# A change to a kernel

A Trainium2 kernel in Tile. Each change is traced through the code before it is run; then its result is given, and at the end why.

## The inputs

From the reference program:

~~~python
D_MODEL = 2048
BATCH = 1
SEQ = 1024
DEPTH = 1
GRID_W = 64
PLE_DIM = 256
D_ATTN = 1024
N_HEADS = 8
N_KV_HEADS = 2
HEAD_DIM = D_ATTN // N_HEADS
ROPE_THETA = 10000.0
Q_BLOCK = 128
D_SSM = 1024
SSM_GROUP = 16
N_SSM_GROUPS = D_SSM // SSM_GROUP
SSM_STATE = 64
DT_MIN = 0.001
DT_MAX = 0.1
D_MIX = D_ATTN + D_SSM
D_KV = N_KV_HEADS * HEAD_DIM
IN_SPLITS = (D_ATTN, D_KV, D_KV, D_ATTN, D_SSM, D_SSM)
D_IN = sum(IN_SPLITS)
EPS = 1e-6
kernel_name = "hybrid_gqa_axialrope_bis5_block"
~~~

The reference program's inputs, by name, type and shape:

~~~text
x: float32 [1, 1024, 2048]
p: float32 [1, 1, 1024, 256]
norm_mix: float32 [1, 2048]
w_in: float32 [1, 2048, 4608]
q_norm: float32 [1, 128]
k_norm: float32 [1, 128]
ssm_a_re: float32 [1, 2, 64, 64]
ssm_a_im: float32 [1, 2, 64, 64]
ssm_log_dt: float32 [1, 2, 64]
ssm_b_re: float32 [1, 2, 64, 64, 16]
ssm_b_im: float32 [1, 2, 64, 64, 16]
ssm_c_re: float32 [1, 2, 64, 16, 64]
ssm_c_im: float32 [1, 2, 64, 16, 64]
ssm_d: float32 [1, 1024]
w_glu: float32 [1, 1024, 2048]
b_glu: float32 [1, 2048]
w_out: float32 [1, 2048, 2048]
norm_ple: float32 [1, 2048]
w_ple_gate: float32 [1, 2048, 2048]
w_ple_proj: float32 [1, 256, 2048]
norm_final: float32 [2048]
~~~

## The kernel

This version passes the check below. Parts that the changes do not touch are left out, as marked.

~~~python
import math
from contextlib import ExitStack
import concourse.bass as bass
import concourse.tile as tile
from concourse import mybir
from concourse.masks import make_identity
from concourse._compat import with_exitstack
F32 = mybir.dt.float32
F32R = mybir.dt.float32r
I32 = mybir.dt.int32
ALU = mybir.AluOpType
AF = mybir.ActivationFunctionType
AX = mybir.AxisListType
SEQ = 1024
DM = 2048
KD = 16
HD = 128
NH = 8
NKV = 2
REP = NH // NKV
NG = 64
T = 8
C = 128
EPS = 1e-6
MAGIC = 12582912.0
# ... lines 26 to 30 left out
NPRM = 57
P_ER, P_EI, P_WR, P_WI, P_WN, P_RC, P_RS, P_CR, P_CI, P_RHO = 0, 8, 16, 24, 32, 40, 47, 54, 55, 56
class Lazy:
    def __init__(self, make):
        self.make, self.t = make, None
    def get(self):
        if self.t is None:
            self.t = self.make()
        return self.t
    def __getitem__(self, idx):
        return Lazy(lambda: self.get()[idx])
def ssm_params(nc, pool, are, aim, ldt, sgn, prm):
    ops = []
    def g(a):
        return a.get() if isinstance(a, Lazy) else a
    def new(dt=F32):
        return Lazy(lambda: pool.tile([128, NG], dt, name="sp", tag="sp", bufs=28))
    def pair():
        return Lazy(lambda: pool.tile([128, 2, NG], F32, name="sq", tag="sq", bufs=10))
    def tt(a, b, op, out=None, eng=nc.vector):
        out = new() if out is None else out
        ops.append(lambda: eng.tensor_tensor(g(out), g(a), g(b), op))
        return out
    def mul(a, b, out=None):
        return tt(a, b, ALU.mult, out)
    def ts(a, s1, op0, s2=None, op1=None, out=None):
        out = new() if out is None else out
        if s2 is None:
            ops.append(lambda: nc.vector.tensor_scalar(g(out), g(a), s1, None, op0))
        else:
            ops.append(lambda: nc.vector.tensor_scalar(g(out), g(a), s1, s2, op0, op1))
        return out
    def stt(a, s, b, op0, op1, out=None):
        out = new() if out is None else out
        ops.append(lambda: nc.vector.scalar_tensor_tensor(g(out), g(a), s, g(b), op0, op1))
        return out
    def rnd(a):
        return ts(ts(a, MAGIC, ALU.add), -MAGIC, ALU.add)
    def horner(x, coefs):
        acc = ts(x, coefs[-1], ALU.mult)
        for c in coefs[-2::-1]:
            acc = stt(acc, c, x, ALU.add, ALU.mult)
        return acc
    def pow2(n):
        t = ts(n, 127.0, ALU.add, 8388608.0, ALU.mult)
        i = new(I32)
        ops.append(lambda: nc.vector.tensor_copy(g(i), g(t)))
        return Lazy(lambda: g(i).bitcast(F32))
    def exp_parts(x):
        n = rnd(ts(x, 1.0 / math.log(2.0), ALU.mult))
        r = stt(n, -LN2_HI, x, ALU.mult, ALU.add)
        r = stt(n, -LN2_LO, r, ALU.mult, ALU.add)
        p = horner(r, [1.0 / math.factorial(k) for k in range(1, 9)])
        n1 = ts(n, -126.0, ALU.max, 127.0, ALU.min)
        n2 = ts(tt(n, n1, ALU.subtract), -126.0, ALU.max, 127.0, ALU.min)
        return p, pow2(n1), pow2(n2)
    def both(a):
        return Lazy(lambda: g(a)[:, None, :].to_broadcast((128, 2, NG)))
    def cmul(a, b, eng=nc.vector):
        t1 = tt(a, both(b[:, 0]), ALU.mult, pair(), eng)
        t2 = tt(a, both(b[:, 1]), ALU.mult, pair(), eng)
        out = pair()
        tt(t1[:, 0], t2[:, 1], ALU.subtract, out[:, 0], eng)
        tt(t1[:, 1], t2[:, 0], ALU.add, out[:, 1], eng)
        return out
    def col(j):
        return prm[:, :, j]
    def cols(part, j, step):
        return prm[part, :, j : j + step + 1 : step].rearrange("p g r -> p r g")
    def copy(out, a, eng=nc.vector):
        ops.append(lambda: eng.tensor_copy(g(out), g(a)))
    x = ts(ldt, -250.0, ALU.max, 150.0, ALU.min)
    p, f1, f2 = exp_parts(x)
# ... lines 104 to 114 left out
    r = stt(k, -PI3, r, ALU.mult, ALU.add)
    half = ts(k, 0.5, ALU.mult)
    d = tt(half, rnd(half), ALU.subtract)
    sg1 = stt(d, -8.0, d, ALU.mult, ALU.mult)
    sg = ts(sg1, 1.0, ALU.add)
# ... lines 120 to 124 left out
    cm1 = tt(mul(cm, sg), sg1, ALU.add)
    cs = ts(cm1, 1.0, ALU.add, out=u[:, 0])
    ph = u
    for _ in range(3):
# ... lines 129 to 134 left out
    ts(ph[:, 1], -1.0, ALU.mult, out=conj[:, 1])
    pl = nc.gpsimd
    for j in range(7):
        copy(cols(slice(0, 128), P_RC + j, P_RS - P_RC), rot, pl)
        if j < 6:
            rot = cmul(rot, rot, pl)
    lam = pair()
    l1 = tt(mul(em1, cs), cm1, ALU.add)
    li = mul(rho, sn, lam[:, 1])
    mul(rho, cs, lam[:, 0])
    den = tt(mul(lre, lre), mul(aim, aim), ALU.add)
    rden = new()
    ops.append(lambda: nc.vector.reciprocal(g(rden), g(den)))
    mul(tt(mul(l1, lre), mul(li, aim), ALU.add), rden, col(P_CR))
    mul(tt(mul(li, lre), mul(l1, aim), ALU.subtract), rden, col(P_CI))
# ... lines 150 to 152 left out
    e0 = pair()
    ops.append(lambda: nc.vector.memset(g(e0[:, 0]), 1.0))
    ops.append(lambda: nc.vector.memset(g(e0[:, 1]), 0.0))
    e = e0
    fw, bw = slice(0, 64), slice(64, 128)
    for n in range(T + 1):
        if n < T:
# ... lines 160 to 166 left out
        if n < T:
            e = cmul(e, lam) if n else lam
    return ops
class Kernel:
    NBIG = 33
    BUFS = {
        "W": 2, "tab": 1, "E": 1, "WT": 1, "r1": 1, "r2": 1, "vr": 1, "z": 1,
        "tz": 2, "tq": 2, "zz": 1, "t4": 1,
    }
    XRAW = ("tz", "tq", "zz", "t4")
    CYCLE = ("W", "W", "tab", "E", "WT", "r1", "r2", "vr", "z")
    W_DMA, W_SPLIT = 4, 2
    SSM_PERIOD = 13
    def __init__(self, ctx, tc, ins, out):
        self.tc, self.nc, self.ctx = tc, tc.nc, ctx
        self.i, self.out = ins, out
        def pool(name, **kw):
            return ctx.enter_context(tc.tile_pool(name=name, **kw))
# ... lines 185 to 187 left out
        self.sm = pool("sm", bufs=1)
# ... lines 189 to 192 left out
    def bg(self, gen):
        self.bgs.append(gen)
    def tick(self):
        for g in list(self.bgs):
            try:
                next(g)
            except StopIteration:
                self.bgs.remove(g)
    def drain(self):
        while self.bgs:
            self.tick()
    def b4(self, name, shape=(128, SEQ), dt=F32):
        return self.big.tile(list(shape), dt, name=name, tag="big")
    def t2k(self, tag, shape=(128, 512), dt=F32):
        pool = self.sm if tag in self.XRAW else self.sp
        return pool.tile(list(shape), dt, name=tag, tag=tag, bufs=self.BUFS[tag])
    def cyc(self, tags=CYCLE):
        self.ncyc += 1
        return self.t2k(tags[(self.ncyc - 1) % len(tags)])
    def psA(self, name):
        return self.ps.tile([128, SEQ], F32, name=name, tag="A", bufs=2)
    def psC(self, name, shape=(128, 512)):
        return self.ps.tile(list(shape), F32, name=name, tag="C", bufs=4)
    @staticmethod
    def half(h):
        return slice(512 * h, 512 * h + 512)
    def split(self, H, L, src, scale=None):
        nc = self.nc
        if scale is None:
            nc.scalar.copy(H, src)
            nc.vector.tensor_tensor(L, src, H.bitcast(F32), ALU.subtract)
        else:
            nc.scalar.activation(H, src, AF.Copy, scale=scale)
            nc.vector.scalar_tensor_tensor(L, src, scale, H.bitcast(F32), ALU.mult, ALU.subtract)
    def split_pool(self, H, L, src):
        nc = self.nc
        nc.gpsimd.tensor_copy(H, src)
        nc.gpsimd.tensor_tensor(L, src, H.bitcast(F32), ALU.subtract)
    def rsqrt(self, ss, n, out):
        nc = self.nc
        m = ss.shape[-1]
        w = self.t2k("tq", (128, 3, NH * T))
        v, r, t = w[:, 0, :m], w[:, 1, :m], w[:, 2, :m]
        nc.vector.tensor_scalar(v, ss, 1.0 / n, EPS, ALU.mult, ALU.add)
        nc.scalar.activation(r, v, AF.Sqrt)
        nc.vector.reciprocal(r, r)
        nc.vector.tensor_tensor(t, r, r, ALU.mult)
        nc.vector.tensor_tensor(t, t, v, ALU.mult)
        nc.vector.tensor_scalar(t, t, -0.5, 1.5, ALU.mult, ALU.add)
        nc.vector.tensor_tensor(out, r, t, ALU.mult)
    def colsum(self, sqs, more=None):
        pc = self.psC("cs")
        for i, sq in enumerate(sqs):
            for b in range(4):
                c, s = 4 * i + b, slice(128 * b, 128 * b + 128)
                self.nc.tensor.matmul(
                    pc[:, c : c + 1], sq[:, s], self.ones[:, 0:1], start=True, stop=more is None
                )
                if more is not None:
                    self.nc.tensor.matmul(pc[:, c : c + 1], more[i][:, s], self.ones[:, 0:1], start=False, stop=True)
        return pc[:, 0 : 4 * len(sqs)]
    def spread(self, cols):
        dg = self.t2k("tq", (128, 4, 128))
        for b in range(4):
            self.nc.vector.tensor_scalar(dg[:, b], self.ident, cols[:, b : b + 1], None, ALU.mult)
        return dg.rearrange("p b c -> p (b c)")
    def rows(self, dg):
        pc = self.psC("bc")
        self.nc.tensor.matmul(pc, self.ones, dg, start=True, stop=True)
        return pc
    def w_plan(self):
        q = []
        def tile_(w, nk):
            q.extend((w[:, 128 * j : 128 * min(j + 4, nk)], min(4, nk - j)) for j in range(0, nk, 4))
        w_in = self.i["w_in"]
        first = self.order[:2]
        for j in range(4):
            for kind, n in first:
                q.append((w_in[self.COL[kind] + n, :, self.half(j)], 4))
        for kind, n in self.order[2:]:
            tile_(w_in[self.COL[kind] + n], KD)
        for _ in range(2):
            for n in range(8):
# ... lines 276 to 285 left out
    def w_dma(self):
        src, k = self.wq[len(self.w_raw)]
        raw = self.wp.tile([128, 512], F32, name="wraw", tag="wraw", bufs=3)
        self.nc.sync.dma_start(raw[:, : k * 128], src)
        self.w_raw.append(raw)
    def w_split(self):
        n = len(self.w_hl)
        k = self.wq[n][1]
        H = self.wp.tile([128, 4, 128], F32R, name="wH", tag="wH", bufs=4)
        L = self.wp.tile([128, 4, 128], F32R, name="wL", tag="wL", bufs=4)
        self.split(H[:, :k], L[:, :k], self.w_raw[n].rearrange("p (k m) -> p k m", m=128)[:, :k])
        self.w_raw[n] = None
        self.w_hl.append((H, L))
    def w_next(self):
        n = self.wi
        while len(self.w_raw) < min(n + self.W_DMA + 1, len(self.wq)):
            while len(self.w_hl) < len(self.w_raw) - 2:
                self.w_split()
            self.w_dma()
        while len(self.w_hl) < min(n + self.W_SPLIT + 1, len(self.wq)):
            self.w_split()
        self.wi += 1
        r = self.w_hl[n]
        self.w_hl[n] = None
        return r
    def consts(self):
        nc, c = self.nc, self.const
        self.vec = c.tile([128, 80], F32, name="vec")
        nc.sync.dma_start(self.vec, self.i["vec"])
        self.g_mix = self.vec[:, 0:16]
        self.g_ple = self.vec[:, 16:32]
        self.g_fin = self.vec[:, 32:48]
        self.b_glu = self.vec[:, 48:64]
        self.g_q = self.vec[:, 64:65]
        self.g_k = self.vec[:, 65:66]
        self.ident = c.tile([128, 128], F32, name="ident")
        make_identity(nc, self.ident)
        self.ones = c.tile([128, 128], F32, name="ones")
        nc.gpsimd.memset(self.ones, 1.0)
        self.mask = c.tile([128, C], F32, name="mask")
        nc.gpsimd.memset(self.mask, 1.0)
        nc.gpsimd.memset(self.mask[0:64, 0:1], 0.0)
        nc.gpsimd.memset(self.mask[64:128, C - 1 : C], 0.0)
        self.dT = c.tile([64, NG], F32, name="dT")
        self.rope_t = c.tile([128, 2, 64], F32, name="rope_t")
        self.Bm = []
        for j in range(2):
            t = c.tile([128, 2, 2, 48], F32, name=f"Bm{j}")
            nc.gpsimd.memset(t, 0.0)
            self.Bm.append(t)
        self.rq = c.tile([128, NH * T], F32, name="rq")
        self.rqs = c.tile([128, NH * T], F32, name="rqs")
        self.rk = c.tile([128, T], F32, name="rk")
        self.xsq = c.tile([128, SEQ], F32, name="xsq")
    def scratch(self):
        def d(name, shape=(128, SEQ)):
            return self.dr.tile(list(shape), F32, name=name)
        self.d_u = [d(f"d_u{n}", (T, 128, C)) for n in range(8)]
        self.d_y = [d(f"d_y{n}", (T, 128, C)) for n in range(8)]
        self.d_ga = [d(f"d_ga{n}") for n in range(8)]
        self.d_gs = [d(f"d_gs{n}") for n in range(8)]
        self.d_q = [d(f"d_q{n}") for n in range(NH)]
        self.d_k = [d(f"d_k{n}") for n in range(NKV)]
        self.d_v = [d(f"d_v{n}") for n in range(NKV)]
        self.d_o = [d(f"d_o{n}") for n in range(NH)]
        self.d_h = [[d(f"d_h{f}_{n}", (128, 512)) for n in range(KD)] for f in range(2)]
        self.d_prm = d("d_prm", (128, NG, NPRM))
    def x_dma(self, k):
        if k >= KD:
            return
        for h in range(2):
            xt = self.xp.tile([128, 512], F32, name="xraw", tag="xraw", bufs=10)
            self.nc.sync.dma_start(xt, self.i["xT"][k][:, self.half(h)])
            self.xraw.append(xt)
    def x_split(self, k):
        nc = self.nc
        H = self.b4(f"hH{k}", dt=F32R)
        L = self.b4(f"hL{k}", dt=F32R)
        self.hH.append(H)
        self.hL.append(L)
        for h in range(2):
            s = self.half(h)
            xt = self.xraw.pop(0)
            self.split(H[:, s], L[:, s], xt, self.g_mix[:, k : k + 1])
            if k == 0:
                nc.scalar.activation(self.xsq[:, s], xt, AF.Square)
            else:
                sq = self.xp.tile([128, 512], F32, name="xq", tag="xq", bufs=4)
                eng = nc.vector if h else nc.gpsimd
                if h:
                    nc.scalar.activation(sq, xt, AF.Square)
                else:
                    nc.gpsimd.tensor_tensor(sq, xt, xt, ALU.mult)
                eng.tensor_tensor(self.xsq[:, s], self.xsq[:, s], sq, ALU.add)
    def x_rstd(self):
        self.rstd = self.xsq
        pc = self.colsum([self.xsq[:, self.half(h)] for h in range(2)])
        yield
        self.rsqrt(pc, DM, self.rk)
        dg = [self.spread(self.rk[:, 4 * h : 4 * h + 4]) for h in range(2)]
        for _ in range(4):
            yield
        for h in range(2):
            r = self.rows(dg[h])
            self.nc.vector.tensor_copy(self.xsq[:, self.half(h)], r)
        yield
    def mm_k(self, ps, w, kk, k):
        nc = self.nc
        H, L = w
        rH, rL = self.hH[k], self.hL[k]
        for h in range(2):
            s = self.half(h)
            nc.tensor.matmul(ps[h], H[:, kk, :], rH[:, s], start=(k == 0), stop=False)
            nc.tensor.matmul(ps[h], H[:, kk, :], rL[:, s], start=False, stop=False)
        for h in range(2):
            nc.tensor.matmul(ps[h], L[:, kk, :], rH[:, self.half(h)], start=False, stop=(k == KD - 1))
    def psA2(self, name):
        t = self.psA(name)
        return [t[:, 0:512], t[:, 512:1024]]
    def inproj(self, kind, n, ps=None):
        ps = self.psA2(f"z{kind}{n}") if ps is None else ps
        for k in range(KD):
            if k % 4 == 0:
                w = self.w_next()
            self.mm_k(ps, w, k % 4, k)
            self.tick()
        self.bg(getattr(self, "fin_" + kind)(n, ps))
    def evac(self, ps, h):
        z = self.t2k("tz")
        self.nc.vector.tensor_tensor(z, ps[h], self.rstd[:, self.half(h)], ALU.mult)
        return z, self.half(h)
    def fin_u(self, j, ps):
        for h in range(2):
            z, s = self.evac(ps, h)
            yield
            self.nc.sync.dma_start(
                self.d_u[j][4 * h : 4 * h + 4].rearrange("t f c -> f t c"), z.rearrange("p (t c) -> p t c", t=4)
            )
    def fin_gate(self, dst, ps):
        for h in range(2):
            z, s = self.evac(ps, h)
            self.nc.scalar.activation(z, z, AF.Silu)
            yield
            yield
            self.nc.sync.dma_start(dst[:, s], z)
    def fin_ga(self, j, ps):
        return self.fin_gate(self.d_ga[j], ps)
    def fin_gs(self, j, ps):
        return self.fin_gate(self.d_gs[j], ps)
    def fin_v(self, j, ps):
        nc = self.nc
        zs = [self.evac(ps, h) for h in range(2)]
        for _ in range(4):
            yield
        os_ = []
        for z, s in zs:
            pc = self.psC("vtr")
            for b in range(4):
                nc.tensor.transpose(pc[:, 128 * b : 128 * b + 128], z[:, 128 * b : 128 * b + 128], self.ident)
            o = self.t2k("tq")
            nc.scalar.copy(o, pc)
            os_.append((o, s))
            yield
        for o, s in os_:
            yield
            nc.sync.dma_start(self.d_v[j][:, s], o)
    def rope_ap(self, which, p, h):
        n = p.stop - p.start
        if p.start < 64:
            return self.rope_t[p, which, 0:16][:, None, :, None].to_broadcast((n, 4, 16, 8))
        a = self.rope_t[p, which, 32 * h : 32 * h + 32].rearrange("p (t j) -> p t j", t=4)
        return a[:, :, None, :].to_broadcast((n, 4, 16, 8))
    def rope(self, z, g, dst):
        nc = self.nc
        def v4(a):
            return a.rearrange("p (t b j) -> p t b j", t=4, j=8)
        nc.vector.tensor_scalar(z, z, g, None, ALU.mult)
        yield
        yield
        t2 = self.t2k("t4", (128, SEQ))
        for a in range(4):
            b = a ^ 1
            nc.sync.dma_start(t2[32 * b : 32 * b + 32], z[32 * a : 32 * a + 32])
        for _ in range(4):
            yield
        for h in range(2):
            s = self.half(h)
            for p in (slice(0, 64), slice(64, 128)):
                nc.vector.tensor_tensor(v4(t2[p, s]), v4(t2[p, s]), self.rope_ap(1, p, h), ALU.mult)
                nc.vector.tensor_tensor(v4(z[p, s]), v4(z[p, s]), self.rope_ap(0, p, h), ALU.mult)
                yield
            nc.vector.tensor_tensor(z[:, s], z[:, s], t2[:, s], ALU.add)
        yield
        yield
        nc.sync.dma_start(dst, z)
    def sumsq(self, ps):
        nc = self.nc
        z = self.t2k("zz", (128, SEQ))
        sqs = []
        for h in range(2):
            s = self.half(h)
            nc.vector.tensor_tensor(z[:, s], ps[h], self.rstd[:, s], ALU.mult)
            sq = self.t2k("tq")
            nc.scalar.activation(sq, z[:, s], AF.Square)
            sqs.append(sq)
        for _ in range(5):
            yield
        return z, self.colsum(sqs)
    def fin_q(self, j, ps):
        nc = self.nc
        z, pc = yield from self.sumsq(ps)
        nc.vector.tensor_copy(self.rq[:, T * j : T * j + T], pc)
        yield from self.rope(z, self.g_q, self.d_q[j])
        if j == NH - 1:
            self.rsqrt(self.rq, HD, self.rqs)
            nc.vector.tensor_scalar(self.rqs, self.rqs, HD ** -0.5, None, ALU.mult)
            nc.vector.tensor_scalar(self.rq, self.rqs, -1.0, None, ALU.mult)
    def fin_k(self, j, ps):
        nc = self.nc
        z, pc = yield from self.sumsq(ps)
        self.rsqrt(pc, HD, self.rk)
        for h in range(2):
            dg = self.spread(self.rk[:, 4 * h : 4 * h + 4])
            yield
            yield
            yield
            s = self.half(h)
            nc.vector.tensor_tensor(z[:, s], self.rows(dg), z[:, s], ALU.mult)
            yield
        yield from self.rope(z, self.g_k, self.d_k[j])
    def params(self, pool):
        nc = self.nc
        src = {}
        for k in ("a_re", "a_im", "ldt"):
            src[k] = pool.tile([128, NG], F32, name=k)
            nc.sync.dma_start(src[k], self.i[k])
        nc.sync.dma_start(self.dT[32:48], self.i["dT"])
        nc.sync.dma_start(self.rope_t, self.i["rope"])
        sgn = pool.tile([128, 1], F32, name="sgn")
        nc.gpsimd.memset(sgn[0:64], 1.0)
        nc.gpsimd.memset(sgn[64:128], -1.0)
        prm = pool.tile([128, NG, NPRM], F32, name="prm")
        for n, op in enumerate(ssm_params(nc, pool, src["a_re"], src["a_im"], src["ldt"], sgn, prm)):
            op()
            if n % 3 == 2:
                yield
        nc.sync.dma_start(self.d_prm, prm)
    def ssm_load(self, b):
        sm, nc = self.sp, self.nc
        pb = sm.tile([128, 2, NPRM], F32, name="pb", tag="pb", bufs=2)
        nc.sync.dma_start(pb, self.d_prm[:, 2 * b : 2 * b + 2, :])
        bc = sm.tile([128, 2, 4, 16], F32, name="bc", tag="bc", bufs=2)
        nc.sync.dma_start(bc, self.i["bc"][:, 2 * b : 2 * b + 2])
        return pb, bc
    def ssm_outer(self, dst, xr, xi, pb, cols):
        gp, sm = self.nc.gpsimd, self.sp
        sh = (128, 2, T, 16)
        m1 = sm.tile([128, 2, T, 16], F32, name="m1", tag="p1", bufs=1)
        m2 = sm.tile([128, 2, T, 16], F32, name="m2", tag="p2", bufs=1)
        def wide(a):
            return a[:, :, None, :].to_broadcast(sh)
        def pw(j):
            return pb[:, :, j : j + T][:, :, :, None].to_broadcast(sh)
        for ri, (ja, jb, op) in enumerate(cols):
            gp.tensor_tensor(m1, wide(xr), pw(ja), ALU.mult)
            gp.tensor_tensor(m2, wide(xi), pw(jb), ALU.mult)
            gp.tensor_tensor(dst[:, ri].rearrange("p g (t h) -> p g t h", t=T), m1, m2, op)
    def ssm_E(self, b, pb, bc):
        sm, gp = self.sp, self.nc.gpsimd
        m1 = sm.tile([128, 2, 16], F32, name="m1", tag="p1", bufs=1)
        m2 = sm.tile([128, 2, 16], F32, name="m2", tag="p2", bufs=1)
        bb = sm.tile([128, 2, 2, 16], F32, name="bb", tag="bb", bufs=1)
# ... lines 558 to 565 left out
        E = self.t2k("E", (128, 2, 2, 128))
        self.ssm_outer(E, bb[:, 0], bb[:, 1], pb, ((P_ER, P_EI, ALU.subtract), (P_EI, P_ER, ALU.add)))
        return E
    def ssm_W(self, b, pb, bc):
        sm, gp = self.sp, self.nc.gpsimd
        W = self.t2k("W", (128, 2, 2, 128))
        self.ssm_outer(W, bc[:, :, 2], bc[:, :, 3], pb, ((P_WR, P_WI, ALU.subtract), (P_WN, P_WR, ALU.subtract)))
        dd = sm.tile([64, 2, 16], F32, name="dd", tag="dd", bufs=1)
# ... lines 574 to 578 left out
        )
        tab = self.t2k("tab", (128, 2, 2, C))
        gp.memset(tab[:, 0, :, 0:1], 1.0)
        gp.memset(tab[:, 1, :, 0:1], 0.0)
        t1 = sm.tile([128, 2, 2, C // 2], F32, name="tb1", tag="p1", bufs=1)
        t2 = sm.tile([128, 2, 2, C // 2], F32, name="tb2", tag="p2", bufs=1)
# ... lines 585 to 594 left out
        d0 = sm.tile([128, 2, C], F32, name="d0", tag="d0", bufs=1)
# ... lines 596 to 603 left out
    def ssm_WT(self, E):
        nc = self.nc
        tr = self.psC("etr", (128, 2, 2, 128))
        for ri in range(2):
            for g in range(2):
                nc.tensor.transpose(tr[:, ri, g, :], E[:, ri, g, :], self.ident)
        WT = self.t2k("WT", (128, 2, 2, 128))
        nc.scalar.copy(WT, tr)
        return WT
    def ssm_U(self, b):
        U = self.sp.tile([128, 2, C], F32, name="U", tag="U", bufs=2)
        j, g0 = b // 4, (b % 4) * 32
        for g in range(2):
            self.nc.sync.dma_start(U[:, g, :], self.d_u[j][:, g0 + 16 * g : g0 + 16 * g + 16, :])
        return U
    def ssm(self):
        nc, sm = self.nc, self.sp
# ... lines 621 to 624 left out
        E = self.ssm_E(0, *ld[0])
        Wn = self.ssm_W(0, *ld[0])
        U = self.ssm_U(0)
        for _ in range(6):
            yield
        WT = self.ssm_WT(E)
        for _ in range(6):
            yield
        def f(a):
            return a.rearrange("p g c -> p (g c)")
        for b in range(nb):
# ... lines 636 to 638 left out
            V = self.psC("V", sh)
            for g in range(2):
                for ri in range(2):
                    nc.tensor.matmul(V[:, ri, C * g : C * g + C], WT[:, ri, g, :], U[:, g, :], start=True, stop=True)
            kp = self.psC("kp", (128, 2, T, 16))
            for g in range(2):
                for ri in range(2):
                    nc.tensor.matmul(kp[0:48, g], Bm[:, ri, g, :], W[:, ri, g, :], start=(ri == 0), stop=(ri == 1))
            cs = f(tab[:, 0])[:, None, :].to_broadcast(sh)
            sn = f(tab[:, 1])[:, None, :].to_broadcast(sh)
            t1, t2, vr, z = (self.t2k(tag, sh) for tag in ("r1", "r2", "vr", "z"))
            nc.vector.tensor_tensor(t1, V, cs, ALU.mult)
            nc.vector.tensor_tensor(t2, V, sn, ALU.mult)
            nc.vector.tensor_tensor(vr[:, 0], t1[:, 0], t2[:, 1], ALU.add)
            nc.vector.tensor_tensor(vr[:, 1], t1[:, 1], t2[:, 0], ALU.subtract)
            df = f(d0)
            N = 2 * C
# ... lines 656 to 670 left out
            k0 = sm.tile([16, 2, 16], F32, name="k0", tag="k0", bufs=1)
            nc.vector.tensor_tensor(k0, kp[32:48, :, 0, :], dd[32:48], ALU.add)
            ks = sm.tile([48, 2, T, 16], F32, name="ks", tag="ks", bufs=1)
# ... lines 674 to 676 left out
            if b + 1 < nb:
                E = self.ssm_E(b + 1, *ld[(b + 1) % 2])
            left -= 1
            yield
            u1, u2 = self.t2k("r1", sh), self.t2k("r2", sh)
            nc.vector.tensor_tensor(u1, z, cs, ALU.mult)
            nc.vector.tensor_tensor(u2, z, sn, ALU.mult)
            S = self.t2k("vr", sh)
# ... lines 685 to 690 left out
            kd = self.dr.tile([16, 2, 240], F32, name="kd", tag="kd", bufs=3)
# ... lines 692 to 696 left out
            M = sm.tile([128, 2, 128], F32, name="M", tag="M", bufs=1)
            for g in range(2):
                src = kd[:, g, :]
                nc.sync.dma_start(M[:, g, :], bass.AP(kd.tensor, src.offset, [[16, T], [480, 16], [1, 128]]))
            for _ in range(2):
                left -= 1
# ... lines 703 to 707 left out
            if b + 1 < nb:
                WT = self.ssm_WT(E)
# ... lines 710 to 713 left out
            Y = self.psC("Y", (128, 2, C))
            for g in range(2):
                nc.tensor.matmul(Y[:, g], M[:, g, :], U[:, g, :], start=True, stop=False)
                for ri in range(2):
                    nc.tensor.matmul(
                        Y[:, g], W[:, ri, g, :], S[:, ri, C * g : C * g + C], start=False, stop=(ri == 1)
                    )
            ys = sm.tile([128, 2, C], F32, name="ys", tag="ys", bufs=1)
# ... lines 722 to 729 left out
            if b + 1 < nb:
                U = Un
# ... lines 732 to 734 left out
    def load_split(self, name, src, raw, pool=False):
        H, L = self.b4(name + "H", dt=F32R), self.b4(name + "L", dt=F32R)
        raw = self.t2k(raw, (128, SEQ))
        self.nc.sync.dma_start(raw, src)
        yield
        for h in range(2):
            yield
            s = self.half(h)
            if pool:
                self.split_pool(H[:, s], L[:, s], raw[:, s])
            else:
                self.split(H[:, s], L[:, s], raw[:, s])
        self.att[name] = (H, L)
    def load_ga(self, h):
        ga = self.b4(f"ga{h}")
        self.nc.sync.dma_start(ga, self.d_ga[h])
        self.att[f"ga{h}"] = ga
    def attn_scores(self, b):
        nc, sm = self.nc, self.sp
# ... lines 754 to 756 left out
        S = self.psA(f"S{h}_{t}")
        qs = slice(C * t, C * t + C)
        for n in range(2):
            s = self.half(n)
            nc.tensor.matmul(S[:, s], qH[:, qs], kH[:, s], start=True, stop=False)
            nc.tensor.matmul(S[:, s], qH[:, qs], kL[:, s], start=False, stop=False)
        for n in range(2):
            s = self.half(n)
            nc.tensor.matmul(S[:, s], qL[:, qs], kH[:, s], start=False, stop=True)
        col = T * h + t
        mx = sm.tile([128, 4], F32, name="mx", tag="mx", bufs=6)
        return S, mx, col
    def attn_max(self, S, mx, col):
        nc = self.nc
        nc.vector.reduce_max(mx[:, 0:1], S, axis=AX.X)
        nc.vector.tensor_tensor(mx[:, 1:2], mx[:, 0:1], self.rq[:, col : col + 1], ALU.mult)
    def attn_exp(self, S, mx, col):
        P = self.b4(f"P{col}")
        self.nc.scalar.activation(
            P, S, AF.Exp, bias=mx[:, 1:2], scale=self.rqs[:, col : col + 1], accum_out=mx[:, 2:3]
        )
        return P, mx
    def attn_norm(self, P, mx):
        nc = self.nc
        nc.scalar.activation(P[:, 512:1024], P[:, 512:1024], AF.Copy, scale=mx[:, 3:4])
        nc.vector.tensor_scalar(P[:, 0:512], P[:, 0:512], mx[:, 3:4], None, ALU.mult)
    def attn_tr(self, P, PT, bi):
        nc = self.nc
        for hf in range(2):
            pc = self.psC("ptr", (128, 4, 128))
            for b in range(4):
                nc.tensor.transpose(pc[:, b], P[:, 512 * hf + 128 * b : 512 * hf + 128 * b + 128], self.ident)
            H, L = PT[hf]
            o = slice(128 * bi, 128 * bi + 128)
            nc.scalar.copy(H[:, :, o], pc)
            nc.vector.tensor_tensor(L[:, :, o], pc, H[:, :, o].bitcast(F32), ALU.subtract)
    def attn_pv(self, o, PT, h, hf):
        nc = self.nc
        vH, vL = self.att[f"v{h // REP}"]
        H, L = PT[hf]
        for k in range(4):
            kt = 4 * hf + k
            ks = slice(128 * kt, 128 * kt + 128)
            nc.tensor.matmul(o, vH[:, ks], H[:, k], start=(kt == 0), stop=False)
            nc.tensor.matmul(o, vH[:, ks], L[:, k], start=False, stop=False)
            nc.tensor.matmul(o, vL[:, ks], H[:, k], start=False, stop=(kt == 7))
    def attn_first(self):
        yield
        yield
        yield
        yield from self.load_split("k0", self.d_k[0], "zz")
        yield from self.load_split("q0", self.d_q[0], "t4")
        yield from self.load_split("v0", self.d_v[0], "zz")
        self.load_ga(0)
    def attn_next(self, h):
        if h % REP == 0:
            yield from self.load_split(f"k{h // REP}", self.d_k[h // REP], "zz", True)
            yield from self.load_split(f"v{h // REP}", self.d_v[h // REP], "t4", True)
        yield from self.load_split(f"q{h}", self.d_q[h], "zz" if h % 2 else "t4", True)
        self.load_ga(h)
    def attention(self):
        nc = self.nc
        NB = NH * T
        P, PT = {}, {}
        for b in range(NB + 4):
            if b < NB:
                h, t = b // T, b % T
                if t == 1 and h + 1 < NH:
                    self.bg(self.attn_next(h + 1))
                st = self.attn_scores(b)
# ... lines 827 to 833 left out
            if 0 <= c < NB:
                if c % 2 == 0:
                    PT[c // 2] = [
                        (self.b4("PTH", (128, 4, 256), F32R), self.b4("PTL", (128, 4, 256), F32R)) for _ in range(2)
                    ]
                self.attn_tr(P.pop(c)[0], PT[c // 2], c % 2)
            if 1 <= b <= NB:
                self.attn_norm(*P[b - 1])
# ... lines 842 to 845 left out
            if c >= 0:
                h, pr = c // T, (c % T) // 2
                if c % 2 == 0:
                    self.o_ps = self.psC("pv", (128, 256))
                self.attn_pv(self.o_ps, PT[c // 2], h, c % 2)
                if c % 2 == 1:
                    del PT[c // 2]
                    ga = self.att[f"ga{h}"]
                    s = slice(256 * pr, 256 * pr + 256)
                    nc.vector.tensor_tensor(ga[:, s], self.o_ps, ga[:, s], ALU.mult)
                    if pr == 3:
                        nc.sync.dma_start(self.d_o[h], ga)
            self.tick()
    def hl(self, name):
        return self.b4(name, (128, 2, 512), F32R)
    def mm_half(self, ps, nk, xs):
        nc = self.nc
        for k in range(nk):
            if k % 4 == 0:
                H, L = self.w_next()
# ... lines 866 to 868 left out
            x = xs[k]
            nc.tensor.matmul(ps, H[:, k % 4], x[:, 0], start=(k == 0), stop=False)
            nc.tensor.matmul(ps, H[:, k % 4], x[:, 1], start=False, stop=False)
            nc.tensor.matmul(ps, L[:, k % 4], x[:, 0], start=False, stop=(k == nk - 1))
            if k % 2:
                self.tick()
    def y_load(self, hf):
        raw = []
        for j in range(8):
            t = self.cyc()
            self.nc.sync.dma_start(
                t.rearrange("p (t c) -> p t c", t=4),
                self.d_y[j][4 - 4 * hf : 8 - 4 * hf].rearrange("t f c -> f t c"),
            )
            raw.append(t)
        return raw
    def y_gelu(self, raw):
        for t in raw:
            self.nc.scalar.activation(t, t, AF.Gelu_apprx_tanh)
    def y_first(self, raw):
        for _ in range(8):
            yield
        self.y_gelu(raw)
    def y_split(self, hf, raw, yg, pool=False):
        split = self.split_pool if pool else self.split
        for j in range(8):
            x = self.hl(f"yg{hf}_{j}")
            v = x.rearrange("p r (t c) -> p r t c", t=4)
            split(v[:, 0], v[:, 1], raw[j].rearrange("p (t c) -> p t c", t=4)[:, ::-1, :])
            yg[j] = x
            yield
    def o_load(self, hf, mix, js=range(8)):
        for j in js:
            t = self.cyc()
            self.nc.sync.dma_start(t, self.d_o[j][:, self.half(hf)])
            yield
            yield
            x = self.hl(f"ma{hf}_{j}")
            self.split(x[:, 0], x[:, 1], t)
            mix[j] = x
    def fin_glu(self, hf, n, pv, pg, gs, mix):
        nc = self.nc
        sg = self.t2k("tz")
        nc.scalar.activation(sg, pg, AF.Sigmoid, bias=self.b_glu[:, n + 8 : n + 9])
        nc.vector.scalar_tensor_tensor(sg, pv, self.b_glu[:, n : n + 1], sg, ALU.add, ALU.mult)
        nc.vector.tensor_tensor(sg, sg, gs, ALU.mult)
        yield
        x = self.hl(f"ms{hf}_{n}")
        self.split(x[:, 0], x[:, 1], sg)
        mix[8 + n] = x
    def fin_h(self, hf, n, ph, xr, hg):
        nc = self.nc
        acc = self.xsq[:, 0:512]
        nc.vector.tensor_tensor(xr, ph, xr, ALU.add)
        x = self.hl(f"hg{hf}_{n}")
        self.split(x[:, 0], x[:, 1], xr, self.g_ple[:, n : n + 1])
        hg[n] = x
        if n == 0:
            nc.scalar.activation(acc, xr, AF.Square)
        else:
            s2 = self.t2k("tz")
            nc.scalar.activation(s2, xr, AF.Square)
            nc.gpsimd.tensor_tensor(acc, acc, s2, ALU.add)
        yield
        nc.sync.dma_start(self.d_h[hf][n], xr)
    def h_rstd(self):
        yield
        yield
        pc = self.colsum([self.xsq[:, 0:512]])
        yield
        self.rsqrt(pc, DM, self.rk[:, 0:4])
        dg = self.spread(self.rk[:, 0:4])
        yield
        yield
        self.nc.vector.tensor_copy(self.xsq[:, 0:512], self.rows(dg))
    def fin_g(self, hf, n, pg, pp, ho, hp):
        nc = self.nc
        acc = self.xsq[:, 512:1024]
        t = self.t2k("tz")
        nc.vector.tensor_tensor(t, pg, self.xsq[:, 0:512], ALU.mult)
        nc.scalar.activation(t, t, AF.Sigmoid)
        last = hf == 1 and n == 15
        if last:
            nc.scalar.activation(self.rk[:, 0:1], self.ones[:, 0:1], AF.Sqrt)
        nc.vector.tensor_tensor(t, pp, t, ALU.mult)
        eng = nc.vector if last else nc.gpsimd
        eng.tensor_tensor(hp, ho, t, ALU.add)
        if last:
            self.last_sq = self.t2k("tq")
            nc.scalar.activation(self.last_sq, hp, AF.Square)
            return
        yield
        if n == 0:
            nc.scalar.activation(acc, hp, AF.Square)
        else:
            s2 = self.t2k("tq")
            nc.scalar.activation(s2, hp, AF.Square)
            nc.gpsimd.tensor_tensor(acc, acc, s2, ALU.add)
    def finish(self, hf, hs):
        nc = self.nc
        acc = self.xsq[:, 512:1024]
        if hf == 0:
            for _ in range(5):
                yield
        pc = self.colsum([acc], [self.last_sq] if hf == 1 else None)
        yield
        yield
        self.rsqrt(pc, DM, self.rk[:, 0:4])
        dg = self.spread(self.rk[:, 0:4])
        for _ in range(5):
# ... lines 979 to 981 left out
        for n in range(16):
            g = self.g_fin[:, n : n + 1]
            nc.vector.scalar_tensor_tensor(hs[n], hs[n], g, acc, ALU.mult, ALU.mult)
            nc.sync.dma_start(self.out[n][:, self.half(hf)], hs[n])
            if hf == 0:
                yield
    def p_load(self, hf, pT):
        for k in range(2):
            t = self.cyc()
            self.nc.sync.dma_start(t, self.i["pT"][k][:, self.half(hf)])
            yield
            x = self.hl(f"pt{hf}_{k}")
            self.split(x[:, 0], x[:, 1], t)
            pT[k] = x
    def back(self, hf, yg, mix):
        nc = self.nc
        sl = self.half(hf)
        for n in range(8):
            pv, pg = self.psC("gv"), self.psC("gg")
            gs = self.cyc()
            nc.sync.dma_start(gs, self.d_gs[n][:, sl])
            self.mm_half(pv, 8, yg)
            self.mm_half(pg, 8, yg)
            self.bg(self.fin_glu(hf, n, pv, pg, gs, mix))
        hg, hs, pT = {}, [], {}
        for n in range(16):
            ph = self.psC("ph")
            xr = self.cyc()
            nc.sync.dma_start(xr, self.i["xT"][n][:, sl])
            self.mm_half(ph, 16, mix)
            self.bg(self.fin_h(hf, n, ph, xr, hg))
            if n == 12:
                self.bg(self.p_load(hf, pT))
        nyg, nmix = {}, {}
        for n in range(16):
            if n % 2 == 0:
                hp = self.b4(f"h{hf}_{n}", (128, 2, 512))
            pg = self.psC("pg")
            ho = self.cyc()
            nc.sync.dma_start(ho, self.d_h[hf][n])
            if n == 0:
                self.bg(self.h_rstd())
            self.mm_half(pg, 16, hg)
            pp = self.psC("pp")
            self.mm_half(pp, 2, pT)
            hs.append(hp[:, n % 2])
            self.bg(self.fin_g(hf, n, pg, pp, ho, hs[n]))
            if hf == 0 and n == 10:
                raw = self.y_load(1)
            if hf == 0 and n == 11:
                self.y_gelu(raw)
                self.bg(self.y_split(1, raw, nyg))
        self.drain()
        self.bg(self.finish(hf, hs))
        return nyg, nmix
    COL = {"q": 0, "k": 8, "v": 10, "ga": 12, "u": 20, "gs": 28}
    order = [("u", j) for j in range(8)]
    for _a, _b in zip(
        [("k", 0), ("k", 1), ("v", 0), ("v", 1)] + [("q", j) for j in range(NH)],
        [("ga", j) for j in range(8)] + [("gs", j) for j in range(4)],
    ):
        order += [_a, _b]
    order += [("gs", j) for j in range(4, 8)]
    def run(self):
        self.hH, self.hL, self.xraw, self.att = [], [], [], {}
        self.consts()
        self.scratch()
        self.w_plan()
        first = [self.psA2("zf0"), self.psA2("zf1")]
        xpool = self.tc.tile_pool(name="xp", bufs=1)
        self.xp = xpool.__enter__()
        self.w_dma()
        self.x_dma(0)
        self.w_dma()
        self.x_dma(1)
        self.x_dma(2)
        self.x_dma(3)
        self.w_split()
        self.x_split(0)
        self.x_split(1)
        for k in range(KD):
            if k % 4 == 0:
                w = [self.w_next(), self.w_next()]
            for n in range(2):
                self.mm_k(first[n], w[n], k % 4, k)
            self.x_dma(k + 4)
            if k + 2 < KD:
                self.x_split(k + 2)
        xpool.__exit__(None, None, None)
        prm_pool = self.tc.tile_pool(name="prm", bufs=1)
        pool = prm_pool.__enter__()
        params = self.params(pool)
        next(params)
        third = [self.psC("zt0"), self.psC("zt1")]
        kind, j = self.order[2]
        for k in range(KD):
            if k % 4 == 0:
                w = self.w_next()
            self.mm_k(third, w, k % 4, k)
            if k == 10:
                self.bg(params)
            if k == 1:
                self.bg(self.x_rstd())
            if k == 8:
                for n in range(2):
                    self.bg(getattr(self, "fin_" + self.order[n][0])(self.order[n][1], first[n]))
            self.tick()
        self.bg(getattr(self, "fin_" + kind)(j, third))
        for i, (kind, j) in enumerate(self.order[3:]):
            if i == 5:
                assert params not in self.bgs
                prm_pool.__exit__(None, None, None)
                self.sp = self.ctx.enter_context(self.tc.tile_pool(name="ssm", bufs=1))
                self.ssm_gen = self.ssm()
                self.bg(self.ssm_gen)
            if i == len(self.order) - 4:
                assert self.ssm_gen not in self.bgs
                raw = self.y_load(0)
                self.bg(self.attn_first())
                self.bg(self.y_first(raw))
            self.inproj(kind, j)
        self.drain()
        yg, mix = {}, {}
        for b in self.attention():
            if b == T * (NH - 1) + 2:
                self.bg(self.y_split(0, raw, yg, True))
            elif b == NH * T + 3:
                self.bg(self.o_load(0, mix))
        for hf in range(2):
# ... lines 1111 to 1116 left out
def kernel_body(ctx: ExitStack, tc: tile.TileContext, ins: dict, out: bass.AP):
    with tc.manual_schedule():
        Kernel(ctx, tc, ins, out).run()
# ... lines 1120 to 1122 left out
    def tok(m):
        d = m.shape[-1]
        return m.reshape(C, T, d).transpose(2, 1, 0).reshape(d // 128, 128, SEQ)
    def w(m):
        k, n = m.shape
        return m.reshape(k // 128, 128, n // 128, 128).transpose(2, 1, 0, 3).reshape(n // 128, 128, k)
    def vec(v):
        return v.reshape(-1, 128).T
    def st(m):
        return m.transpose(0, 2, 1).reshape(128, NG)
# ... lines 1133 to 1169 left out
def unlayout(o):
    import numpy as np
    return np.ascontiguousarray(o.reshape(DM, T, C).transpose(2, 1, 0).reshape(1, SEQ, DM))
_INS = ["xT", "pT", "w_in", "w_glu", "w_out", "w_gate", "w_proj", "vec", "dT", "a_re", "a_im", "ldt", "bc", "rope"]
def kernel(**inputs):
# ... lines 1175 to 1181 left out
    for name in _INS:
        arr = laid[name]
        arrays[f"in_{name}_dram"] = arr
        aps[name] = nc.dram_tensor(
            f"in_{name}_dram", arr.shape, _mybir.dt.from_np(arr.dtype), kind="ExternalInput"
        ).ap()
    out = nc.dram_tensor("out_0_dram", (KD, 128, SEQ), _mybir.dt.float32, kind="ExternalOutput").ap()
# ... lines 1189 to 1193 left out
~~~

## The check

Each version is built for the chip and then run in the instruction-level simulator with its race detector on. The run must end, and the outputs must be finite and agree with the reference within bounds. A version can fail by a data race, a semaphore race, a deadlock, NaN or inf, wrong values, a read of memory that it has not written, or a refusal by the build. The simulator fills memory that was never written with NaN and refuses most reads of bytes that still belong to an earlier tile. Tile gives a tile its slot at its first write; tiles of one tag take their slots in the order in which the code first writes them, while other ready work may be reordered; a deadlock over slots is found when the kernel is built.

## Change 1, to the kernel above

~~~diff
--- before.py
+++ after.py
@@ -322,6 +322,8 @@
         make_identity(nc, self.ident)
         self.ones = c.tile([128, 128], F32, name="ones")
         nc.gpsimd.memset(self.ones, 1.0)
+        self.ones_r = c.tile([128, 2], F32R, name="ones_r")
+        nc.vector.tensor_copy(self.ones_r, self.ones[:, 0:2])
         self.mask = c.tile([128, C], F32, name="mask")
         nc.gpsimd.memset(self.mask, 1.0)
         nc.gpsimd.memset(self.mask[0:64, 0:1], 0.0)
@@ -358,25 +360,29 @@
             self.nc.sync.dma_start(xt, self.i["xT"][k][:, self.half(h)])
             self.xraw.append(xt)
     def x_split(self, k):
-        nc = self.nc
         H = self.b4(f"hH{k}", dt=F32R)
         L = self.b4(f"hL{k}", dt=F32R)
         self.hH.append(H)
         self.hL.append(L)
         for h in range(2):
             s = self.half(h)
-            xt = self.xraw.pop(0)
-            self.split(H[:, s], L[:, s], xt, self.g_mix[:, k : k + 1])
+            self.split(H[:, s], L[:, s], self.xraw[2 * k + h], self.g_mix[:, k : k + 1])
+    def x_sq(self, k):
+        nc = self.nc
+        for h in range(2):
+            s = self.half(h)
+            xt = self.xraw[2 * k + h]
+            self.xraw[2 * k + h] = None
             if k == 0:
                 nc.scalar.activation(self.xsq[:, s], xt, AF.Square)
+                continue
+            sq = self.xp.tile([128, 512], F32, name="xq", tag="xq", bufs=4)
+            if h:
+                nc.scalar.activation(sq, xt, AF.Square)
             else:
-                sq = self.xp.tile([128, 512], F32, name="xq", tag="xq", bufs=4)
-                eng = nc.vector if h else nc.gpsimd
-                if h:
-                    nc.scalar.activation(sq, xt, AF.Square)
-                else:
-                    nc.gpsimd.tensor_tensor(sq, xt, xt, ALU.mult)
-                eng.tensor_tensor(self.xsq[:, s], self.xsq[:, s], sq, ALU.add)
+                nc.gpsimd.tensor_tensor(sq, xt, xt, ALU.mult)
+            eng = nc.vector if h else nc.gpsimd
+            eng.tensor_tensor(self.xsq[:, s], self.xsq[:, s], sq, ALU.add)
     def x_rstd(self):
         self.rstd = self.xsq
         pc = self.colsum([self.xsq[:, self.half(h)] for h in range(2)])
@@ -481,16 +487,25 @@
     def sumsq(self, ps):
         nc = self.nc
         z = self.t2k("zz", (128, SEQ))
-        sqs = []
+        pc = self.psC("cs", (128, T, 2))
         for h in range(2):
             s = self.half(h)
             nc.vector.tensor_tensor(z[:, s], ps[h], self.rstd[:, s], ALU.mult)
+        for h in range(2):
+            s = self.half(h)
             sq = self.t2k("tq")
             nc.scalar.activation(sq, z[:, s], AF.Square)
-            sqs.append(sq)
-        for _ in range(5):
-            yield
-        return z, self.colsum(sqs)
+            hl = self.t2k("t4", (128, 2, 512), F32R)
+            self.split(hl[:, 0], hl[:, 1], sq)
+            for _ in range(6):
+                yield
+            for b in range(4):
+                t, c = 4 * h + b, slice(128 * b, 128 * b + 128)
+                for r in range(2):
+                    nc.tensor.matmul(
+                        pc[:, t], hl[:, r, c], self.ones_r, start=(r == 0), stop=(r == 1)
+                    )
+        return z, pc[:, :, 0]
     def fin_q(self, j, ps):
         nc = self.nc
         z, pc = yield from self.sumsq(ps)
@@ -1058,7 +1073,9 @@
         self.x_dma(3)
         self.w_split()
         self.x_split(0)
+        self.w_split()
         self.x_split(1)
+        self.x_sq(0)
         for k in range(KD):
             if k % 4 == 0:
                 w = [self.w_next(), self.w_next()]
@@ -1067,6 +1084,8 @@
             self.x_dma(k + 4)
             if k + 2 < KD:
                 self.x_split(k + 2)
+            if k + 1 < KD:
+                self.x_sq(k + 1)
         xpool.__exit__(None, None, None)
         prm_pool = self.tc.tile_pool(name="prm", bufs=1)
         pool = prm_pool.__enter__()
~~~

### Trace

**1. Hunks, in order.**
- `consts`: new `ones_r` [128, 2] F32R in the const pool, filled by VectorE from `self.ones[:, 0:2]`.
- `x_split`/`x_sq`: the squares leave `x_split`; `self.xraw` is indexed `2 * k + h` instead of popped; tags "xraw" (10) and "xq" (4).
- `sumsq`: one PSUM tile `pc` (128, 8, 2) of tag "C"; squares split into an F32R pair of tag "t4" (1); 12 yields instead of 5; two-column F32R matmuls; returns `pc[:, :, 0]`.
- `run`: a second `w_split()` before the loop, `x_sq(0)` ahead of it, `x_sq(k + 1)` inside it.

**2. `ones_r`.** Who writes it before the first matmul? `nc.gpsimd.memset(self.ones, 1.0)` stands just above the `tensor_copy`, and Tile orders the two engines. All 128 × 2 elements are written, and 1.0 survives rounding. The growth is 8 bytes plus padding, so no sum is needed.

**3. `xraw` indices.** Before the loop `x_dma(0..3)` append entries 0..7. `x_split(0)` reads 0, 1; `x_split(1)` reads 2, 3; `x_sq(0)` reads 0, 1 and sets them to None.
- k=0: `x_dma(4)` appends 8, 9; `x_split(2)` reads 4, 5; `x_sq(1)` reads 2, 3.
- k=7: `x_dma(11)` appends 22, 23; `x_split(9)` reads 18, 19; `x_sq(8)` reads 16, 17.
- k=13: `x_split(15)` reads 30, 31; k=14: `x_sq(15)` reads 30, 31; k=15 does neither.

No entry is None when read, because `x_split(k)` always precedes `x_sq(k)`.

**4. Slots of "xraw".** Does the longer life outrun 10 buffers? At `x_dma(k + 4)`, `x_sq(k)` is already in the program, so tiles k+1..k+3 are live, six in all, and two more make eight. It fits. "xq" tiles are written and consumed inside one call.

**5. `xsq` order.** `x_sq(0)` writes both halves on ScalarE, and later calls add, h=0 on GpSimd and h=1 on VectorE. Does GpSimd's multiply feeding its own add matter? The Trainium skill's GPSIMD page warns about partitions that a different core wrote; here each core reads the partitions that it wrote itself, and Tile tracks the tiles as well. The last accumulation, at k=14, precedes `xpool.__exit__` and `x_rstd`. Closed.

**6. The extra `w_split`.** Raw 0 and raw 1 have been issued by the two `w_dma()` calls, so `self.w_raw[1]` exists. Then `w_next` with n=0: `w_raw` is 2 and `w_hl` is 2.
- The inner test `len(w_hl) < len(w_raw) - 2` gives 2<0, 2<1, 2<2, all false, so raws 2, 3, 4 are issued. Raws 0 and 1 are already split, so three are live with "wraw" bufs=3. Fits.
- `w_hl` < 3: split 2.

n=1: 3<3 is false, raw 5 is issued with 3, 4, 5 live; split 3. The pairs `wH` 0..3 take all four slots. The next pair is made at k=4, after the matmuls of k=0..3 that read pairs 0 and 1. In the old order split 1 came inside the first `w_next`, and the state after it is the same. No deadlock here.

**7. Operands of the new matmul.** `nc.tensor.matmul(pc[:, t], hl[:, r, c], self.ones_r, ...)`: stationary [128 × 128] F32R, moving [128 × 2] F32R, output [128 × 2] F32 in PSUM at byte 8t. Both inputs share a dtype. H is written as F32R by `nc.scalar.copy`, L by VectorE with an F32R output, just as the weights are in `w_split`. H is read as `H.bitcast(F32)` for the subtraction. The result is the column sum of H + L in both columns, shape [128, 2] against [128, 2]. Is a two-column F32R moving operand allowed? The Trainium skill does not say; two is even, aligned and far below 512.

**8. Accumulation bits.** For each t, r=0 has start and r=1 accumulates. The PSUM page of the skill says that a first matmul clears the bits, not the data, of the whole bank on its quadrants. Could the start of t+1 spoil t? Group t has closed by then: r=0 and r=1 are adjacent in the loop and no group is open across another. The h=0 columns 0..3 keep their data while h=1 starts columns 4..7. All 16 floats are written before the read. Nothing reads the bank between the halves, so no collision arises.

**9. Numbers out.** `pc[:, :, 0]` is [128, 8], stride 2. `fin_q` copies it into `rq[:, T*j : T*j+T]`, eight wide. `fin_k` calls `rsqrt(pc, HD, self.rk)` with m=8 and `rk` is [128, 8]. Index t = 4h + b, the same token block as the old column `4 * i + b`. H + L keeps nearly full precision, so the values agree.

**10. Timing of `fin_k` against the next one ("zz" and "t4", one buffer each).** Yields: `sumsq` 12, the two halves 4 each = 8, `rope` 2+4+4+2 = 12; total 32, hence 33 segments. `k0` is order index 8 and `k1` index 10, two projections or 32 ticks apart. With segment 1 of `fin_k(0)` at tick 1, its last segment, `nc.sync.dma_start(dst, z)`, falls in tick 33, which is also the first segment of `fin_k(1)`. Does the second z get written ahead of the last read of the first? `tick` walks `list(self.bgs)` in insertion order and `fin_k(0)` stands earlier, so the store is issued first. The wait of VectorE on it points backwards. There is no slack, but it holds.

"t4": hl of h=0 lives in segments 1 to 7, hl of h=1 in 7 to 13, `t2` in 23 to 31. In segment 7 the four blocks' matmuls on the first hl precede the next h's write of the second. `fin_k(1)` asks at tick 33, after `t2` is finished. `rk` is rewritten at tick 45, long after `fin_k(0)` used it.

`fin_q` has 24 yields in a 32-tick spacing, so it is looser. `attn_first` takes "t4" and "zz" only from the last projection, index 35, while q7 is index 30.

**11. "tq" (2).** The square is now consumed by `split` in its own segment instead of being held five ticks. `rsqrt` and `spread` come from segment 13 on, one generator at a time. `fin_v(0)` starts at tick 65, where `fin_k(1)` has only its store left. Its two `o` tiles therefore meet no third holder.

**12. PSUM tag "C" (4).** `pc` now stays live from its first write in segment 7 to segment 13. What shares the tag? `ssm` takes V, kp, the transpose tile and Y; the transpose tile is copied out in `ssm_WT` at once. V is read just after its matmuls. kp's printed reads follow in the same block, with some lines left out. With `pc`, V and kp live, a fourth slot is still there. Python's early `self.psC` call takes no slot, since the slot comes at the first write. By what is printed there is no cycle, although part of `ssm` is left out.

**13. Weighing.** The riskiest new access is the reuse of "zz" at tick 33 by `fin_k(1)`, with exactly no slack; `for g in list(self.bgs)` closes it, as the older generator runs first. The second is `pc` held over six ticks among four banks, which counts out at three live. The third is the two-column F32R matmul, for which no rule was found either way. Indices, slots and values all close, so the forecast is a pass.

Verdict before the run: it passes the check (chance of passing: 86 in 100).

### Result

The version passed the check.

## Why change 1 passed

A near version deadlocked:

~~~text
DeadlockException: Deadlock detected!
Tile zz_2888 (needed by I-2890, InstTensorTensor from kernel.py::493) is waiting for a slot of tag 'zz' (without tag= or offset=, a tile's tag is its name) of pool 'sm' (bufs=1); all of that tag's slots are held by zz_2281.
Tile dd_3009 (needed by I-3010, InstTensorTensor from kernel.py::588) is waiting for a slot of tag 'dd' (without tag= or offset=, a tile's tag is its name) of pool 'ssm' (bufs=1); all of that tag's slots are held by dd_2752.
If the tiles on a line above must be live at the same time, raise bufs= for their tag or give some of them another tag.
  line 1207, in kernel: with _tile.TileContext(nc) as tc:
~~~

From that version to this one:

~~~diff
--- before.py
+++ after.py
@@ -323,6 +323,6 @@
         self.ones = c.tile([128, 128], F32, name="ones")
         nc.gpsimd.memset(self.ones, 1.0)
-        self.ones_r = c.tile([128, 1], F32R, name="ones_r")
-        nc.vector.tensor_copy(self.ones_r, self.ones[:, 0:1])
+        self.ones_r = c.tile([128, 2], F32R, name="ones_r")
+        nc.vector.tensor_copy(self.ones_r, self.ones[:, 0:2])
         self.mask = c.tile([128, C], F32, name="mask")
         nc.gpsimd.memset(self.mask, 1.0)
@@ -488,5 +488,5 @@
         nc = self.nc
         z = self.t2k("zz", (128, SEQ))
-        pc = self.psC("cs", (128, T))
+        pc = self.psC("cs", (128, T, 2))
         for h in range(2):
             s = self.half(h)
@@ -504,7 +504,7 @@
                 for r in range(2):
                     nc.tensor.matmul(
-                        pc[:, t : t + 1], hl[:, r, c], self.ones_r, start=(r == 0), stop=(r == 1)
+                        pc[:, t], hl[:, r, c], self.ones_r, start=(r == 0), stop=(r == 1)
                     )
-        return z, pc
+        return z, pc[:, :, 0]
     def fin_q(self, j, ps):
         nc = self.nc
@@ -522,6 +522,7 @@
         for h in range(2):
             dg = self.spread(self.rk[:, 4 * h : 4 * h + 4])
-            for _ in range(5):
-                yield
+            yield
+            yield
+            yield
             s = self.half(h)
             nc.vector.tensor_tensor(z[:, s], self.rows(dg), z[:, s], ALU.mult)
@@ -1052,9 +1053,9 @@
     order = [("u", j) for j in range(8)]
     for _a, _b in zip(
-        [("k", 0), ("k", 1), ("v", 0)] + [("q", j) for j in range(NH)],
-        [("ga", j) for j in range(8)] + [("gs", j) for j in range(3)],
+        [("k", 0), ("k", 1), ("v", 0), ("v", 1)] + [("q", j) for j in range(NH)],
+        [("ga", j) for j in range(8)] + [("gs", j) for j in range(4)],
     ):
         order += [_a, _b]
-    order += [("gs", j) for j in range(3, 8)] + [("v", 1)]
+    order += [("gs", j) for j in range(4, 8)]
     def run(self):
         self.hH, self.hL, self.xraw, self.att = [], [], [], {}
~~~

The place closest to breaking is the single "zz" slot between `fin_k(0)` and `fin_k(1)`. `sumsq` now yields 12 times, the two halves of `fin_k` yield 4 each, and `rope` yields 12: 32 yields, 33 segments. `k0` and `k1` are two projections of 16 ticks apart. So the last read of z, `nc.sync.dma_start(dst, z)`, falls in the tick of the next first write of "zz", and `for g in list(self.bgs)` runs the older generator first.

The near version has `for _ in range(5)` in `fin_k` where this one has three bare yields. That makes 36 yields, 37 segments: the second z is first written four ticks ahead of the first one's store. Its message fits: zz_2888, needed by I-2890, an InstTensorTensor, waits on zz_2281. Line 493 is the multiply into z in `sumsq`. The message does not name the generators, but the count leaves only `fin_k(1)` waiting on `fin_k(0)`: `q0` follows `k1` by 64 ticks, and `fin_q` has 25 segments in a 32-tick spacing. In the near version the last product and the last add of `rope` for `fin_k(0)` fall in segments 34 and 35, so on VectorE they stand behind the blocked write of tick 33, and the store that would free the slot waits for them. The "dd" line is likely a consequence, since the add into the tile `k0` of `ssm` reads dd on VectorE, the engine of the blocked z write.

The rule, inferred from this deadlock: with one slot, and the engines' order fixed as by `tc.manual_schedule()` here, no work that the earlier tile's last use waits for may stand behind the next tile's first write on the same queue.

The other differing lines (`ones_r` width, `order`) leave the k0 to k1 distance unchanged. Their separate effect is not run.

The trace in hindsight. The forecast was right. Step 10 decided it: 12 + 8 + 12 = 32 yields, 33 segments against a 32-tick spacing, with the older generator first; the near version's 37 segments deadlocked. Counts between 33 and 37 were not run, so the "no slack" of steps 10 and 13 is counted to the store and not shown: in the passing version the last VectorE use of z is already in segment 31. Step 12 rested partly on left-out lines of `ssm`, and step 7 left the two-column F32R operand open. The pass settles both for the build and the simulator; it settles nothing about the chip.

To carry over. When yields are added to a background generator that holds a tile of a one-buffer tag, count its segments against the ticks until the next generator of that tag starts, and where they meet in one tick check which runs first.
